# A change to a kernel

A Trainium2 kernel in Tile. Each change is traced through the code before it is run; then its result is given, and at the end why.

## The inputs

From the reference program:

~~~python
D_MODEL = 2048
BATCH = 1
SEQ = 256
DEPTH = 2
N_A = DEPTH // 2
N_B = DEPTH - N_A
N_HEADS = 16
HEAD_DIM = D_MODEL // N_HEADS
CONV_WIDTH = 3
D_FF = 4 * D_MODEL
BLOCK_Q = 128
NORM_EPS = 1e-6
kernel_name = "yoco_shortconv_stickbreaking_sandwich"
_drawn_inputs = setup_inputs
def setup_inputs(seed: int = 0) -> dict:
    key = jax.random.key(seed)
    ks = jax.random.split(key, 16)
    D = D_MODEL
    f32 = jnp.float32
    def nrm(k, shape, fan_in):
        return jax.random.normal(k, shape, f32) * (fan_in ** -0.5)
    def gain(k, shape):
        return 1.0 + 0.02 * jax.random.normal(k, shape, f32)
    return {
        "x": jax.random.normal(ks[0], (BATCH, SEQ, D), f32),
        "a_w_in": nrm(ks[1], (N_A, D, 3 * D), D),
        "a_conv_w": nrm(ks[2], (N_A, CONV_WIDTH, D), CONV_WIDTH),
        "a_w_out": nrm(ks[3], (N_A, D, D), D),
        "kv_norm_g": gain(ks[4], (D,)),
        "w_kv": nrm(ks[5], (D, 2 * D), D),
        "b_w_q": nrm(ks[6], (N_B, D, D), D),
        "b_w_o": nrm(ks[7], (N_B, D, D), D),
        "mix_pre_g": gain(ks[8], (DEPTH, D)),
        "mix_post_g": gain(ks[9], (DEPTH, D)),
        "mlp_pre_g": gain(ks[10], (DEPTH, D)),
        "mlp_post_g": gain(ks[11], (DEPTH, D)),
        "mlp_w_up": nrm(ks[12], (DEPTH, D, D_FF), D),
        "mlp_w_down": nrm(ks[13], (DEPTH, D_FF, D), D_FF),
    }
def setup_inputs(seed=0):
    import zlib
    import numpy as np
    out = dict(_drawn_inputs(seed))
    spreads = {}
    factors = {'kv_norm_g': 17.354, 'mix_post_g': 2.961, 'mlp_pre_g': 3.238, 'mlp_post_g': 3.686}
    for name, (base, spread) in spreads.items():
        noise = np.random.default_rng([zlib.crc32(name.encode()), seed]).standard_normal(out[name].shape)
        drawn = base * np.exp(spread * noise) if base else spread * noise
        out[name] = __import__('jax').numpy.asarray(drawn.astype(out[name].dtype))
    for name, factor in factors.items():
        out[name] = (out[name] * factor).astype(out[name].dtype)
    return out
~~~

## The kernel

This version passes the check below. Parts that the changes do not touch are left out, as marked.

~~~python
import numpy as np
import concourse.bass as bass
import concourse.tile as tile
from concourse import mybir
from concourse._compat import with_exitstack
F32 = mybir.dt.float32
F32R = mybir.dt.float32r
AF = mybir.ActivationFunctionType
ALU = mybir.AluOpType
P = 128
D = 2048
T = 256
NB = T // P
# ... lines 14 to 17 left out
LEAD = 6
CH = 8
CW = CH * P
HALF = CW // 2
EDGE = 4
# ... lines 23 to 31 stand in the diff
G_MIX0, G_KV, G_MIX1, G_C0, G_C1, G_C2, G_MLP0, G_MLP1 = range(8)
NG = 8
B_POST0, B_MPOST0, B_POST1, B_MPOST1 = range(4)
# ... lines 35 to 41 stand in the diff
        return View(self, [(a, b)], lambda t: t[:, a:b])
    def view(self, spans, ap):
        return View(self, spans, ap)
class View:
    def __init__(self, buf, spans, ap):
        self.buf, self.spans, self.ap = buf, spans, ap
    def w(self):
        return self.ap(self.buf.tile)
    def r(self):
        t = self.ap(self.buf.tile)
        return t.bitcast(F32) if self.buf.dt == F32R else t
    def as3(self, pattern, **sizes):
        return View(self.buf, self.spans, lambda t: self.ap(t).rearrange(pattern, **sizes))
    def bc(self, n):
        return View(self.buf, self.spans, lambda t: self.ap(t).unsqueeze(1).to_broadcast([P, n, self.spans[0][1] - self.spans[0][0]]))
    def on(self, f):
        return View(self.buf, self.spans, lambda t: f(self.ap(t)))
# ... lines 59 to 65 stand in the diff
    def __init__(self, slots):
        self.slots = slots
        self.tasks = []
        self.clock = 0.0
        self.banks = [None] * 8
        self.fifo = {c: [] for c in slots}
# ... lines 72 to 77 stand in the diff
        t.start = t.end = None
        for v in reads:
            b = v.buf
# ... lines 81 to 83 left out
            if not b.home:
                b.reads += [(p, q, t) for p, q in v.spans]
            b.users.append(t)
        for b in own:
# ... lines 88 to 93 stand in the diff
                for p, q in v.spans:
                    for a, z, w in b.writes + b.reads:
                        if a < q and p < z:
                            t.preds.add(w)
            for p, q in v.spans:
                b.writes = [e for e in b.writes if not (p <= e[0] and e[1] <= q)]
                b.reads = [e for e in b.reads if not (p <= e[0] and e[1] <= q)]
# ... lines 101 to 111 stand in the diff
        return t
    def _own(self, b, t):
        b.owner = t
        t.allocs.append(b)
        if b.bank is not None:
# ... lines 117 to 122 stand in the diff
    def place(self):
        tasks, sem = self.tasks, self.SEM
        for t in reversed(tasks):
            d = t.ideal if t.eng == "PE" and not t.side else (t.due if t.due is not None else t.ideal + 25.0)
# ... lines 127 to 133 stand in the diff
        for t in tasks:
            for b in t.allocs:
                live[b] = len(set(b.users))
        turn = {c: 0 for c in self.slots}
        ready = {e: [] for e in ("PE", "DVE", "ACT", "SP", "POOL")}
# ... lines 139 to 149 left out
        table = None
        def slot_time(t):
# ... lines 152 to 158 left out
            at = 0.0
            for c, n in need.items():
                if len(free[c]) < n:
# ... lines 162 to 167 stand in the diff
                if e == "PE":
                    cands = [t for t in lst if t.side]
                    if nxt < len(main) and main[nxt].left == 0:
# ... lines 171 to 221 left out
            for x in t.succs:
                x.left -= 1
                lat = sem if x.eng != e or t.kb else 0.0
                if x.eng == "PE" and x.side:
# ... lines 226 to 239 stand in the diff
                if not live[b] and b.bank is None and b.cls is not None:
                    free[b.cls].append((last_use[b] + sem, b.slot))
# ... lines 242 to 255 left out
def seven(stage, i, q, j):
    if stage == "up":
        return UP_SEVEN if (q, j) != (0, 0) else ()
# ... lines 259 to 266 stand in the diff
    nc = tc.nc
    ctx.enter_context(tc.manual_schedule(engines=None))
    const = ctx.enter_context(tc.tile_pool(name="const", bufs=1))
    pages = ctx.enter_context(tc.tile_pool(name="pages", bufs=1))
    psum = ctx.enter_context(tc.tile_pool(name="ps", bufs=1, space=bass.MemoryType.PSUM))
    plan = Plan(SLOTS)
    def home(shape, dt, name):
        b = Buf(None, shape, dt, name)
        b.home = True
        b.tile = const.tile(shape, dt, name=name)
        return b
    def page(cls, shape, dt, name):
        return Buf(cls, shape, dt, name)
    def bank(i, name):
        return Buf("ps", [P, 512], F32, name, bank=i)
# ... lines 282 to 284 left out
    ones = home([P, P], F32, "ones")
    later = home([P, P], F32, "later")
    causal = home([P, P], F32, "causal")
# ... lines 288 to 293 stand in the diff
    used = [0]
    def g(i, k):
        return gv.view([(i * KD + k, i * KD + k + 1)], lambda t: t[:, i, k : k + 1])
# ... lines 297 to 300 left out
    def sub(v, a, b):
        lo = v.spans[0][0]
        return v.buf.col(lo + a, lo + b)
# ... lines 304 to 311 left out
    def act(out_, in_, func, scale=1.0, bias=0.0, accum=None, **kw):
# ... lines 313 to 322 left out
    def tt(out_, a, b, op, **kw):
        return plan.task(
            "DVE", dve(width(out_)), lambda: nc.vector.tensor_tensor(out_.w(), a.r(), b.r(), op=op),
            [a, b], [out_], **kw
        )
    def stt(out_, a, s, b, op0, op1, **kw):
        return plan.task(
            "DVE", dve(width(out_)) + 0.06,
            lambda: nc.vector.scalar_tensor_tensor(out_.w(), a.r(), val(s), b.r(), op0=op0, op1=op1),
            vs(a, s, b), [out_], **kw
        )
    def ts(out_, a, s0, s1, op0, op1=None, **kw):
        def fn():
            more = {"op1": op1} if op1 is not None else {}
            nc.vector.tensor_scalar(out_.w(), a.r(), val(s0), val(s1), op0=op0, **more)
        return plan.task("DVE", dve(width(out_), False), fn, vs(a, s0, s1), [out_], **kw)
# ... lines 339 to 342 left out
    def load(out_, src, **kw):
        return plan.task("SP", 0.06, lambda: nc.sync.dma_start(out_.w(), src), [], [out_], kb=width(out_) * 0.5, **kw)
    def load_add(out_, src, **kw):
        return plan.task(
            "POOL", 1.2, lambda: nc.gpsimd.dma_start(out_.w(), src, accum_op=ALU.add), [out_], [out_],
            kb=width(out_), **kw
        )
    def store(dst, v, **kw):
        return plan.task("SP", 0.06, lambda: nc.sync.dma_start(dst, v.r()), [v], [], kb=width(v) * 0.5, **kw)
    def mm(out_, lhsT, rhs, dur, start=True, stop=True, side=False, skip=False, **kw):
        return plan.task(
            "PE", dur,
# ... lines 355 to 368 stand in the diff
    once("DVE", 0.1, lambda: nc.vector.memset(eps.tile[:], EPS), [eps.col()])
    once("DVE", 0.2, lambda: nc.vector.memset(mean.tile[:], 1.0 / D), [mean.col()])
# ... lines 371 to 382 left out
    def lower(lo, raw, hi, gain=None):
# ... lines 384 to 387 left out
    def raw_page(name):
        return page("raw", [P, CW], F32, name)
    def split(raw, name, a=0, b=CW, parts=1, gains=None):
        hi, lo = page("hi", [P, CW], F32R, "h" + name), page("lo", [P, CW], F32R, "l" + name)
        n = (b - a) // parts
        for j in range(parts):
            c = (a + j * n, a + (j + 1) * n)
            gain = gains[j] if gains else None
            act(hi.col(*c), raw.col(*c), AF.Copy, scale=1.0 if gain is None else gain)
            lower(lo.col(*c), raw.col(*c), hi.col(*c), gain)
        return hi, lo
    def chunk(w, c, name, parts=1, gains=None):
        raw = raw_page("r" + name)
# ... lines 401 to 403 left out
        return split(raw, name, parts=parts, gains=gains)
# ... lines 405 to 408 left out
    def blk(X, k, i, b):
        o = at4(k % 4, i, b)
        return X[k // 4].view([(o, o + P)], lambda t: t[:, k % 4, i, b, :])
    def both(X, k, i):
        o = at4(k % 4, i)
        return X[k // 4].view([(o, o + NB * P)], lambda t: t[:, k % 4, i, :, :])
# ... lines 415 to 454 stand in the diff
                nc.tensor.matmul(
                    ps.w(), a.w(), w.w(), start=first and j == 0, stop=last and j == 2, skip_group_check=skip
                )
        plan.task("PE", PROD, fn, [xh, xl, hi, lo] + ([] if first else [ps]), [ps])
    class Group:
        def __init__(self, name, w, base, n, X, banks, evict, ks=1, gains=None, XS=None, sevens=(), seeds=None, qbanks=None, start=None):
# ... lines 461 to 464 left out
        def acc(self, b, c):
            if (b, c) not in self.ps:
                self.ps[b, c] = bank(self.banks[b][c], f"acc{b}{c}")
                if self.seeds is not None:
                    act(self.ps[b, c].col(), self.seeds[b][c], AF.Copy)
                    self.begun.add((b, c))
            return self.ps[b, c]
# ... lines 472 to 481 left out
        def half(self, b, c, i, last):
            hi, lo = self.parts(i)
            ps = self.acc(b, c)
            for k in range(self.ks):
                a = (k if self.ks == 2 else c) * HALF
                kk = i * self.ks + k
                product(
                    ps.col(), blk(self.X, kk, 0, b), blk(self.X, kk, 1, b), hi.col(a, a + HALF), lo.col(a, a + HALF),
                    self.first((b, c)), last and k == self.ks - 1, self.seeds is not None or bool(self.sevens),
                )
        def unit(self, b, i, last=False):
            for c in range(len(self.banks[b])):
# ... lines 494 to 517 stand in the diff
            def s(f):
                return form(self.XS, j, 0, f), form(self.XS, j, 1, f)
            def q(i):
                if i not in self.qs:
                    self.qs[i] = bank(self.qbanks[i], f"q{i}")
                return self.qs[i].col()
            def prod(ps, key, xs, part, half):
                hi, lo = part
                c = slice(half * HALF, (half + 1) * HALF)
# ... lines 527 to 541 stand in the diff
            lastseven = [j for j in order if j in self.sevens][-1]
            for b in range(NB):
# ... lines 544 to 570 left out
        def finish(self, b, c):
            self.evict(b, c, self.ps.pop((b, c)).col())
# ... lines 573 to 602 left out
    def run(groups, enter=False, leave=False):
# ... lines 604 to 612 left out
        for gr, i in units[first:last]:
            if i == 0 and gr.start is not None:
                gr.start()
            for b in range(NB):
                gr.unit(b, i, i == gr.n - 1)
            if i == gr.n - 1:
                for b, c in gr.order_out():
# ... lines 620 to 630 stand in the diff
        def __init__(self, name, post, src, dst, gain=None, tbanks=(0, 1), sevens=(), last=False, then=None):
            self.name, self.src, self.dst, self.gain, self.tbanks, self.sevens, self.last = name, src, dst, gain, tbanks, sevens, last
            self.post_row, self.turn, self.then = post, 0, then
            self.ss = [small(4) for _ in range(NB)]
            self.bias = [small() for _ in range(NB)]
            self.r = [small() for _ in range(NB)]
# ... lines 637 to 654 stand in the diff
            if scale is None:
                tt(mg.col(), ps, gp, ALU.mult, soon=1.0)
# ... lines 657 to 665 left out
        def finish(self, b):
# ... lines 667 to 669 left out
            for c in range(4):
                h = self.cols(self.h[b], c)
                stt(h, self.mg[b][c].col(), r, h, ALU.mult, ALU.add, soon=2.0 + c)
                if self.last:
                    store(rows512(self.dst, b, c), h, soon=3.0 + c)
# ... lines 675 to 712 stand in the diff
            r = self.hs[b]
            if self.gain is None:
                act(r, sub(s, 0, 1), AF.Sqrt, bias=eps.col(), scale=1.0 / D)
# ... lines 716 to 719 left out
    def convolution():
        rot = {"i": -1}
# ... lines 722 to 738 stand in the diff
        w = ws["in"]
        def load_x(q):
# ... lines 741 to 765 left out
        def enter(k):
            xp, gain = xpair[k // 2].col(k % 2 * T, (k % 2 + 1) * T).as3("p (b t) -> p b t", b=NB), g(G_MIX0, k)
# ... lines 768 to 778 left out
        def statistics():
            tt(acc.col(0, T), acc.col(0, T), acc.col(T, 2 * T), ALU.add)
            ps = bank(LEAD - 1, "ms")
            mm(ps.col(0, T), mean.col(), acc.col(0, T), 0.44)
            act(rstd, ps.col(0, T), AF.Sqrt, bias=eps.col())
            recip(rstd)
# ... lines 785 to 791 stand in the diff
            v = vring()
            tt(sub(v, 2, T + 2), sx, rstd2, ALU.mult)
            c = convs()
# ... lines 795 to 801 left out
            src = sb.as3("p (b t) -> p b t", b=NB)
# ... lines 803 to 806 left out
        pss = [next_bank("lead") for _ in range(LEAD)]
# ... lines 808 to 818 left out
        for i in range(LEAD // 3, KD):
            new = []
# ... lines 821 to 832 left out
    y = convolution()
    SETS = ([[0, 1], [2, 3]], [[4, 5], [6, 7]])
# ... lines 835 to 841 stand in the diff
        return SETS[s], qset(1 - s)
# ... lines 843 to 849 stand in the diff
                    n = 2 * j + c
                    if add is None:
                        st = page("c2", [P, 512], F32, "relu")
                        act(st.col(), ps, AF.Relu, soon=1.5)
                        st = st.col()
                    else:
# ... lines 856 to 862 stand in the diff
                    else:
                        act(r.col(), tr.col(), AF.Relu, soon=4.0)
# ... lines 865 to 867 left out
                    src = r.col().as3("p (k t) -> p k t", k=4)
                    act(piece(hid, n, 0, b), src, AF.Copy, soon=9.0)
                    tt(piece(hid, n, 1, b), src, piece(hid, n, 0, b), ALU.subtract, soon=10.0)
                    raws[b] = r
# ... lines 872 to 878 stand in the diff
                gr = Group(
                    f"u{i}{q}{j}", ws[f"up{i}{q}"], j * KD, KD, before.X, banks, up_evict(j, banks),
                    XS=before.XS, sevens=seven("up", i, q, j), qbanks=qb,
                )
                run([gr], enter=(q, j) == (0, 0))
            def down_evict(j):
                def evict(b, c, ps, add=None, op=None):
# ... lines 886 to 890 left out
                    to = part[j][b][c].col()
# ... lines 892 to 898 left out
            for j in range(2):
                banks, qb = next_set()
                seeds = None if q == 0 else [[part[j][b][c].col() for c in range(2)] for b in range(NB)]
                gr = Group(
                    f"d{i}{q}{j}", ws[f"dn{i}{q}"], j * KD, KD, hid, banks, down_evict(j),
                    XS=hidS, sevens=seven("dn", i, q, j), seeds=seeds, qbanks=qb,
# ... lines 905 to 911 stand in the diff
    def sublayer(norms, j):
        return lambda b, c, ps: norms.post(b, 2 * j + c, ps)
    mix0 = Norms("mix0", B_POST0, x, hs, gain=G_MLP0, sevens=UP_SEVEN)
    kv = Norms("kv", B_MPOST0, hs, hs)
    mix1 = Norms("mix1", B_POST1, hs, hs, gain=G_MLP1, sevens=UP_SEVEN)
    end = Norms("end", B_MPOST1, hs, out, last=True)
    def two_groups(name, w, X, norms):
        grs = []
# ... lines 920 to 926 stand in the diff
    run(outs, leave=True)
    mlp(0, mix0, kv)
    W3 = T + P
# ... lines 930 to 933 left out
    def abank(name):
        kind = "z" if name == "z" else "other"
        rot[kind] += 1
        return bank((4 if kind == "z" else 6) + rot[kind] % 2, name)
    A = {}
    chain = [None]
    def tabled(t):
        if chain[0] is not None and chain[0] not in t.preds:
            t.preds.add(chain[0])
            chain[0].succs.append(t)
        chain[0] = t
# ... lines 945 to 967 stand in the diff
            [(lo, lo + P), (lo + 2 * P, lo + 3 * P)],
            lambda t: t[:, lo : lo + W3].rearrange("p (a b) -> p a b", b=P)[:, 0:3:2, :],
        )
    cc = causal.view([(0, P)], lambda t: t[:].unsqueeze(1).to_broadcast([P, 2, P]))
    def scores(hd):
        z = bank(4 + hd % 2, "z")
        def fn():
            nc.tensor.matmul(z.tile[:, :T], kview(hd, 0, P).w(), qview(hd, 0, T).w(), start=True, stop=True)
# ... lines 976 to 999 stand in the diff
        def fn():
            nc.tensor.matmul(ex.tile[:], later_r.tile[:], first.w(), start=True, stop=False)
            nc.tensor.matmul(
                ex.tile[:].rearrange("p (a t) -> p a t", a=2)[:, :, P:], ones_r.tile[:],
                second.w().rearrange("p (a t) -> p a t", a=2), start=False, stop=True,
            )
# ... lines 1006 to 1018 stand in the diff
            nc.tensor.matmul(ot.tile[:, P:T], vv[1].w(), sub(a, T, W3).w(), start=False, stop=True)
        plan.task("PE", 0.68, fn, [a] + vv, [ot.col(0, T)], side=True)
# ... lines 1021 to 1041 stand in the diff
                then()
        return evict
    def slots(j):
# ... lines 1045 to 1047 left out
        for p in (a, b):
# ... lines 1049 to 1054 left out
            if p and p - 1 < NH // 4:
                for hd in pair(p - 1):
                    mixed(hd)
# ... lines 1058 to 1063 stand in the diff
    def values(j):
        banks = [[0, 1], [2, 3]] if j else [[4, 5], [6, 7]]
        return Group(f"v{j}", ws[f"v{j}"], 0, KD, kv.X, banks, lambda b, c, ps: keep_v(b, 2 * j + c, ps), gains=k_gains(G_KV, 1))
    groups = [values(0)]
    for j in range(4):
        for i, (kind, scale) in enumerate((("k", lambda b: kv.hs[b]), ("q", lambda b: rq[b]))):
            n = 2 * j + i
            banks = [[(2 * n + b) % 4] for b in range(NB)]
# ... lines 1072 to 1076 left out
    groups[1].start = to_attention
    groups.append(values(1))
# ... lines 1079 to 1088 stand in the diff
    mlp(1, mix1, end)
    plan.settle()
    plan.place()
    table = [None]
# ... lines 1093 to 1110 left out
    ks, ns = zip(*order)
# ... lines 1112 to 1115 left out
def banded(w, cols=CW, sevens=None):
# ... lines 1117 to 1120 left out
    for gi, pairs in enumerate(sevens or ()):
# ... lines 1122 to 1127 left out
def kernel(**inputs):
# ... lines 1129 to 1141 left out
    rows = [a["mix_post_g"][0], a["mlp_post_g"][0], a["mix_post_g"][1], a["mlp_post_g"][1]]
# ... lines 1143 to 1160 left out
    ap = {
        k: nc.dram_tensor(k, v.shape, _mybir.dt.from_np(v.dtype), kind="ExternalInput").ap()
        for k, v in arrays.items()
    }
    hs = nc.dram_tensor("hs", (T, D), _mybir.dt.float32, kind="Internal").ap()
# ... lines 1166 to 1172 left out
~~~

## The check

Each version is built for the chip and then run in the instruction-level simulator with its race detector on. The run must end, and the outputs must be finite and agree with the reference within bounds. A version can fail by a data race, a semaphore race, a deadlock, NaN or inf, wrong values, a read of memory that it has not written, or a refusal by the build. The simulator fills memory that was never written with NaN and refuses most reads of bytes that still belong to an earlier tile. Tile gives a tile its slot at its first write; tiles of one tag take their slots in the order in which the code first writes them, while other ready work may be reordered; a deadlock over slots is found when the kernel is built. The race detector takes semaphore waits and drains, with what follows from them, as order. Queue order serves between TensorE's matmuls and transposes, except in the row-tile case below; on another engine it does not order a compute instruction's write after an earlier compute instruction's read, whatever the distance. It also counts as data races, when nothing orders them, two engines on one PSUM bank and 32-partition quadrant, reads included; two matmuls from different row tiles of one tiling mode into one bank and quadrant; and two Pool instructions in which different Q7 cores both read or both write the same 16 partitions, the cores being counted from each operand's start partition. A wait on an engine's compute instruction covers its earlier compute instructions. Most reads of SBUF or PSUM bytes last written under another tensor's name are refused, padding included.

## Change 1, to the kernel above

~~~diff
--- before.py
+++ after.py
@@ -23,9 +23,10 @@
 FIRST = 2
 QUARTERS = FF // D
 PAIRS = KD // 2
-SLOTS = {"raw": 6, "hi": 6, "lo": 6, "x8": 12, "c2": 15}
+SLOTS = {"raw": 8, "r2": 2, "hi": 6, "lo": 6, "x8": 8, "x4": 6, "c2": 14}
 DMA_US = 0.0034
 PROD = 0.681
+LATER = 14.0
 TABLES = {AF.Sqrt: "sqrt_and_others", AF.Exp: "exp_and_others", AF.Ln: "natural_log"}
 IN_N = [j * KD + i for i in range(KD) for j in range(3)]
 IN_ORDER = [(k, n) for k in range(KD) for n in IN_N[:LEAD]] + [(k, n) for n in IN_N[LEAD:] for k in range(KD)]
@@ -35,7 +36,7 @@
 class Buf:
     def __init__(self, cls, shape, dt, name, bank=None):
         self.cls, self.shape, self.dt, self.name, self.bank = cls, shape, dt, name, bank
-        self.slot = self.tile = self.home = None
+        self.slot = self.tile = self.home = self.closed = None
         self.writes, self.reads, self.users, self.owner = [], [], [], None
     def col(self, a=0, b=None):
         b = self.shape[1] if b is None else b
@@ -59,7 +60,7 @@
 class Task:
     __slots__ = (
         "eng", "dur", "fn", "preds", "succs", "left", "est", "deadline", "allocs", "frees", "start", "end",
-        "seq", "kb", "table", "side", "due", "ideal",
+        "seq", "kb", "table", "side", "due", "ideal", "begun", "heirs",
     )
 class Plan:
     SEM = 0.18
@@ -72,6 +73,7 @@
     def task(self, eng, dur, fn, reads=(), writes=(), side=False, soon=None, kb=0.0, table=None, own=(), after=()):
         t = Task()
         t.eng, t.dur, t.fn, t.seq = eng, dur, fn, len(self.tasks)
+        t.begun, t.heirs = set(), []
         t.preds, t.succs, t.allocs, t.kb, t.table, t.side = set(after), [], [], kb, table, side
         t.due = self.clock + soon if soon is not None else None
         t.ideal = self.clock
@@ -88,6 +90,8 @@
             self._own(b, t)
         for v in writes:
             b = v.buf
+            if b.home and b.name == "dump":
+                continue
             if b.owner is None:
                 self._own(b, t)
             else:
@@ -101,11 +105,16 @@
                 b.writes.append((p, q, t))
             b.users.append(t)
         for v in (*reads, *writes):
+            assert not v.buf.closed, v.buf.name
             if v.buf.owner.__class__ is Task:
-                t.preds.add(v.buf.owner)
+                t.begun.add(v.buf.owner)
         t.preds.discard(t)
+        t.begun -= t.preds
+        t.begun.discard(t)
         for p in t.preds:
             p.succs.append(t)
+        for p in t.begun:
+            p.heirs.append(t)
         self.tasks.append(t)
         if eng == "PE":
             self.clock += dur
@@ -117,6 +126,7 @@
             old = self.banks[b.bank]
             if old is not None:
                 t.preds.update(old.users)
+                old.closed = True
             self.banks[b.bank] = b
         elif b.cls is not None:
             self.fifo[b.cls].append(b)
@@ -127,7 +137,7 @@
             for s in t.succs:
                 d = min(d, s.deadline - t.dur - sem)
             t.deadline = d
-            t.left = len(t.preds)
+            t.left = len(t.preds) + len(t.begun)
             t.est = 0.0
         free = {c: [(0.0, i) for i in range(n)] for c, n in self.slots.items()}
         live = {}
@@ -162,6 +172,14 @@
                     return None
                 at = max(at, free[c][n - 1][0])
             return at
+        def free_to_go(x):
+            lst = ready[x.eng]
+            i = len(lst)
+            if x.eng == "SP":
+                i = 0
+                while i < len(lst) and lst[i].deadline <= x.deadline:
+                    i += 1
+            lst.insert(i, x)
         while done < len(tasks):
             best = None
             for e, lst in ready.items():
@@ -226,14 +244,12 @@
                     lat += 0.35
                 x.est = max(x.est, t.end + lat)
                 if x.left == 0:
-                    lst = ready[x.eng]
-                    if x.eng == "SP":
-                        i = 0
-                        while i < len(lst) and lst[i].deadline <= x.deadline:
-                            i += 1
-                        lst.insert(i, x)
-                    else:
-                        lst.append(x)
+                    free_to_go(x)
+            for x in t.heirs:
+                x.left -= 1
+                x.est = max(x.est, s + 0.01)
+                if x.left == 0:
+                    free_to_go(x)
             for b in t.frees:
                 live[b] -= 1
                 last_use[b] = max(last_use.get(b, 0.0), t.end)
@@ -259,8 +275,8 @@
     if stage == "dn":
         return DN_SEVEN if (q, j) != (QUARTERS - 1, 1) else ()
     return ()
-UP_SEVEN = ()
-DN_SEVEN = ()
+UP_SEVEN = (0, 1, 2)
+DN_SEVEN = (0, 1, 2)
 SUMS_BY_DMA = ()
 @with_exitstack
 def trunk(ctx, tc, x, xT, vecs, rows, ws, hs, out):
@@ -288,6 +304,7 @@
     ident = home([P, P], F32, "ident")
     later_r = home([P, P], F32R, "later_r")
     ones_r = home([P, P], F32R, "ones_r")
+    dump = home([P, 512], F32, "dump")
     stats = home([P, 256], F32, "stats")
     stats.home = False
     stats.owner = True
@@ -355,14 +372,15 @@
             lambda: nc.tensor.matmul(out_.w(), lhsT.w(), rhs.w(), start=start, stop=stop, skip_group_check=skip),
             [lhsT, rhs] + ([] if start else [out_]), [out_], side=side, **kw
         )
-    def transposes(ps, src, n=4):
+    def transposes(tos, srcs):
         def fn():
-            for j in range(n):
+            for j, (to, src) in enumerate(zip(tos, srcs)):
                 nc.tensor.matmul(
-                    ps.w()[:, j * P : (j + 1) * P], src.r()[:, j * P : (j + 1) * P], ident.tile[:],
-                    is_transpose=True, start=j == 0, stop=True, skip_group_check=True,
+                    to.w(), src.r(), ident.tile[:], is_transpose=True, start=j == 0, stop=True, skip_group_check=True
                 )
-        return plan.task("PE", 0.109 * n, fn, [src, ident.col()], [ps], side=True)
+        return plan.task("PE", 0.109 * len(tos), fn, srcs + [ident.col()], tos, side=True)
+    def transposed(to, src):
+        transposes([to.col(j * P, (j + 1) * P) for j in range(4)], [sub(src, j * P, (j + 1) * P) for j in range(4)])
     def once(eng, dur, fn, writes, reads=()):
         return plan.task(eng, dur, fn, reads, writes)
     plan.task("ACT", 0.1, lambda: nc.scalar.dma_start(gv.tile[:], vecs.rearrange("p (g k) -> p g k", g=NG)), [], [gv.view([(0, NG * KD)], None)])
@@ -415,40 +433,31 @@
     def piece(X, c, i, b):
         return X[c].view([(at4(k, i, b), at4(k, i, b) + P) for k in range(4)], lambda t: t[:, :, i, b, :])
     FORM = {"s2": 0, "s4": 1, "s3": 2, "s1": 3}
-    def forms_tile(name):
-        return page("x8", [P, 2, 2, 4, P], F32R, name)
     def form(XS, j, i, f):
-        p, f = j % 2, FORM[f]
-        o = ((p * 2 + i) * 4 + f) * P
-        return XS[j // 2].view([(o, o + P)], lambda t: t[:, p, i, f, :])
-    def make_forms(XS, c, pairs, r0, r1, name):
+        o = (i * 4 + FORM[f]) * P
+        return XS[j].view([(o, o + P)], lambda t: t[:, i, FORM[f], :])
+    def make_forms(XS, pairs, r0, r1, name):
+        lo, n = pairs[0] % 2, len(pairs)
         def part(r, k):
-            lo = (pairs[0] % 2) * 2
-            n = len(pairs)
             return r.view(
-                [((lo + 2 * p + k) * P, (lo + 2 * p + k + 1) * P) for p in range(n)],
-                lambda t: t.rearrange("p (q k t) -> p q k t", k=2, t=P)[:, lo // 2 : lo // 2 + n, k, :],
+                [((lo + p) * 2 * P + k * P, (lo + p) * 2 * P + (k + 1) * P) for p in range(n)],
+                lambda t: t.rearrange("p (q k t) -> p q k t", k=2, t=P)[:, lo : lo + n, k, :],
             )
         a11, a12, a21, a22 = part(r0, 0), part(r0, 1), part(r1, 0), part(r1, 1)
         tt(a22, a21, a22, ALU.subtract)
         tt(a21, a21, a11, ALU.subtract)
         tt(a11, a11, a22, ALU.subtract)
         tt(a12, a12, a11, ALU.subtract)
-        XS[c] = forms_tile(name)
-        for r, f in ((r0, 0), (r1, 2)):
-            lo, n = pairs[0] % 2, len(pairs)
-            src = r.view(
-                [(lo * 2 * P, (lo + n) * 2 * P)], lambda t: t.rearrange("p (q k t) -> p q k t", k=2, t=P)[:, lo : lo + n]
-            )
-            hi, lw = [
-                XS[c].view(
-                    [(((lo + p) * 2 + i) * 4 * P + f * P, ((lo + p) * 2 + i) * 4 * P + (f + 2) * P) for p in range(n)],
-                    lambda t, i=i: t[:, lo : lo + n, i, f : f + 2, :],
-                )
-                for i in range(2)
-            ]
-            act(hi, src, AF.Copy)
-            tt(lw, src, hi, ALU.subtract)
+        for j in pairs:
+            XS[j] = page("x4", [P, 2, 4, P], F32R, f"{name}{j}")
+            for r, f in ((r0, 0), (r1, 2)):
+                src = r.col(j % 2 * 2 * P, (j % 2 + 1) * 2 * P).as3("p (k t) -> p k t", k=2)
+                hi, lw = [
+                    XS[j].view([((i * 4 + f) * P, (i * 4 + f + 2) * P)], lambda t, i=i, f=f: t[:, i, f : f + 2, :])
+                    for i in range(2)
+                ]
+                act(hi, src, AF.Copy)
+                tt(lw, src, hi, ALU.subtract)
     def product(ps, xh, xl, hi, lo, first, last, skip):
         def fn():
             for j, (a, w) in enumerate(((xh, hi), (xh, lo), (xl, hi))):
@@ -494,24 +503,21 @@
                 self.half(b, c, i, last)
         def seven(self, j, last):
             w, base = self.w, self.base + 2 * j
-            r0, r1, r2, r3 = [raw_page(f"r{self.name}{j}{z}") for z in "abcd"]
-            by_dma = j in SUMS_BY_DMA
-            load(r0.col(), w[base], own=(r0, r1, r2, r3))
-            if by_dma:
-                load(r1.col(0, HALF), w[base + 1][:, :HALF])
-                load(
-                    r2.view([(0, CW)], lambda t: t.rearrange("p (a n) -> p a n", a=2)),
-                    w[base + 1][:, HALF:].unsqueeze(1).to_broadcast([P, 2, HALF]),
-                )
-                load_add(r2.col(), w[base])
+            r0, r1, r2 = [raw_page(f"r{self.name}{j}{z}") for z in "abc"]
+            r3 = page("r2", [P, HALF], F32, f"r{self.name}{j}d")
+            load(r0.col(), w[base], own=(r0, r1, r2))
+            load(r1.col(), w[base + 1])
+            b11, b22, b21, b12 = r0.col(0, HALF), r0.col(HALF, CW), r1.col(0, HALF), r1.col(HALF, CW)
+            t1, t2, t3, t4 = r2.col(0, HALF), r2.col(HALF, CW), b12, r3.col()
+            if j in SUMS_BY_DMA:
+                load(t1, w[base + 1][:, HALF:])
+                load_add(t1, w[base][:, :HALF])
+                load_add(t3, w[base][:, HALF:])
             else:
-                load(r1.col(), w[base + 1])
-                tt(
-                    r2.view([(0, CW)], lambda t: t.rearrange("p (a n) -> p a n", a=2)),
-                    r1.col(HALF, CW).bc(2), r0.view([(0, CW)], lambda t: t.rearrange("p (a n) -> p a n", a=2)), ALU.add,
-                )
-            tt(r3.col(0, HALF), r2.col(0, HALF), r0.col(HALF, CW), ALU.add)
-            tt(r3.col(HALF, CW), r3.col(0, HALF), r1.col(0, HALF), ALU.add)
+                tt(t1, b12, b11, ALU.add)
+                tt(t3, b12, b22, ALU.add)
+            tt(t2, t1, b22, ALU.add)
+            tt(t4, t2, b21, ALU.add)
             X, k = self.X, 2 * j
             def a(b, q):
                 return blk(X, k + q, 0, b), blk(X, k + q, 1, b)
@@ -527,15 +533,15 @@
                 product(ps, *xs, hi.col(c.start, c.stop), lo.col(c.start, c.stop), self.first(key), last, True)
             x2 = split(r2, f"{self.name}{j}c")
             prod(q(5), "q5", s("s1"), x2, 0)
-            prod(q(7), "q7", s("s3"), x2, 1)
+            prod(q(6), "q6", s("s2"), x2, 1)
             x0 = split(r0, f"{self.name}{j}a")
             prod(q(1), "q1", a(0, 0), x0, 0)
             prod(self.acc(0, 1).col(), (0, 1), s("s4"), x0, 1)
-            x3 = split(r3, f"{self.name}{j}d")
-            prod(q(6), "q6", s("s2"), x3, 0)
-            prod(self.acc(1, 0).col(), (1, 0), a(1, 1), x3, 1)
-            x1 = split(r1, f"{self.name}{j}b", 0, HALF)
+            x1 = split(r1, f"{self.name}{j}b")
+            prod(q(7), "q7", s("s3"), x1, 1)
             prod(self.acc(0, 0).col(), (0, 0), a(0, 1), x1, 0)
+            x3 = split(r3, f"{self.name}{j}d", 0, HALF)
+            prod(self.acc(1, 0).col(), (1, 0), a(1, 1), x3, 0)
         def mixed(self):
             order = turns(self.sevens, PAIRS)
             self.qs = {}
@@ -620,11 +626,14 @@
                     gr.finish(b, c)
         if leave:
             gr = groups[-1]
-            for b in range(NB):
-                for c in range(2):
-                    for i in range(gr.n - EDGE, gr.n):
-                        gr.half(b, c, i, i == gr.n - 1)
-                    gr.finish(b, c)
+            for c in range(2):
+                for i in range(gr.n - EDGE, gr.n):
+                    gr.half(0, c, i, i == gr.n - 1)
+                gr.finish(0, c)
+            for i in range(gr.n - EDGE, gr.n):
+                gr.unit(1, i, i == gr.n - 1)
+            for c in range(2):
+                gr.finish(1, c)
     def rows512(ap, b, c):
         return ap[b * P : (b + 1) * P, c * 512 : (c + 1) * 512]
     class Norms:
@@ -637,18 +646,19 @@
             self.sq = [small(4) for _ in range(NB)]
             self.hs = [small() for _ in range(NB)]
             self.mg = [[None] * 4 for _ in range(NB)]
-            self.X, self.XS, self.raw = [None] * 4, [None] * 4, {}
+            self.X, self.XS, self.raw, self.tr = [None] * 4, {}, {}, {}
             self.h = None
         def prepare(self):
-            self.gpost = page("x8", [P, D], F32, "gpost")
-            load(self.gpost.col(), rows[self.post_row])
-            self.h = [page("x8", [P, D], F32, f"hh{b}") for b in range(NB)]
+            self.gpost = [page("x4", [P, CW], F32, "gpost") for _ in range(2)]
+            for z, t in enumerate(self.gpost):
+                load(t.col(), rows[self.post_row][:, z * CW : (z + 1) * CW])
+            self.h = [[page("x4", [P, CW], F32, f"hh{b}{z}") for z in range(2)] for b in range(NB)]
             for b in range(NB):
-                load(self.h[b].col(), self.src[b * P : (b + 1) * P, :])
+                for z, t in enumerate(self.h[b]):
+                    load(t.col(), self.src[b * P : (b + 1) * P, z * CW : (z + 1) * CW])
         def cols(self, t, c):
-            return t.col(c * 512, (c + 1) * 512)
+            return t[c // 2].col(c % 2 * 512, (c % 2 + 1) * 512)
         def post(self, b, c, ps, scale=None):
-            dump = page("c2", [P, 512], F32, "dump")
             mg = self.mg[b][c] = page("c2", [P, 512], F32, "mg")
             act(dump.col(), ps, AF.Square, scale=1.0 if scale is None else scale, accum=sub(self.ss[b], c, c + 1), soon=1.0)
             gp = self.cols(self.gpost, c)
@@ -675,38 +685,63 @@
                 else:
                     self.enter(b, c, h)
             if not self.last:
-                store(self.dst[b * P : (b + 1) * P, :], self.h[b].col(), soon=25.0)
+                for z, t in enumerate(self.h[b]):
+                    store(self.dst[b * P : (b + 1) * P, z * CW : (z + 1) * CW], t.col(), soon=25.0)
                 self.squares(b)
                 if b == NB - 1:
                     for c in sorted({j // 2 for j in self.sevens}):
-                        make_forms(self.XS, c, [j for j in self.sevens if j // 2 == c], self.raw[0, c], self.raw[1, c], "us")
+                        make_forms(self.XS, [j for j in self.sevens if j // 2 == c], self.raw[0, c], self.raw[1, c], "us")
         def enter(self, b, c, h):
             if self.X[c] is None:
                 self.X[c] = operand(f"u{c}")
-            ps = bank(self.tbanks[self.turn % len(self.tbanks)], "tr")
-            self.turn += 1
-            transposes(ps.col(), h)
             if any(j // 2 == c for j in self.sevens):
                 self.raw[b, c] = page("c2", [P, 512], F32, "uraw")
-            if self.gain is None:
-                src = ps.col().as3("p (k t) -> p k t", k=4)
-                act(piece(self.X, c, 0, b), src, AF.Copy)
-                tt(piece(self.X, c, 1, b), src, piece(self.X, c, 0, b), ALU.subtract)
+            def new():
+                self.turn += 1
+                return bank(self.tbanks[(self.turn - 1) % (len(self.tbanks) if b else 2)], "tr")
+            def turned(k, src, bs):
+                wide = len(bs) == NB
+                hi, lw = [both(self.X, k, i) if wide else blk(self.X, k, i, bs[0]) for i in range(2)]
+                src = src.as3("p (b t) -> p b t", b=NB) if wide else src
+                gain = g(self.gain, k)
+                act(hi, src, AF.Copy, scale=gain)
+                stt(lw, src, gain, hi, ALU.mult, ALU.subtract)
+            def raw(k, src, b):
+                if (b, c) in self.raw and k // 2 in self.sevens:
+                    act(self.raw[b, c].col(k % 4 * P, (k % 4 + 1) * P), src, AF.Copy, scale=g(self.gain, k), soon=20.0)
+            ks = range(4 * c, 4 * c + 4)
+            if c == 0 or self.gain is None:
+                ps = new()
+                transposes([ps.col(j * P, (j + 1) * P) for j in range(4)], [sub(h, j * P, (j + 1) * P) for j in range(4)])
+                if self.gain is None:
+                    src = ps.col().as3("p (k t) -> p k t", k=4)
+                    act(piece(self.X, c, 0, b), src, AF.Copy)
+                    tt(piece(self.X, c, 1, b), src, piece(self.X, c, 0, b), ALU.subtract)
+                    return
+                for k in ks:
+                    turned(k, ps.col(k % 4 * P, (k % 4 + 1) * P), (b,))
+                for k in ks:
+                    raw(k, ps.col(k % 4 * P, (k % 4 + 1) * P), b)
                 return
-            for k in range(4 * c, 4 * c + 4):
-                j = k % 4
-                src, gain = ps.col(j * P, (j + 1) * P), g(self.gain, k)
-                act(blk(self.X, k, 0, b), src, AF.Copy, scale=gain)
-                stt(blk(self.X, k, 1, b), src, gain, blk(self.X, k, 0, b), ALU.mult, ALU.subtract)
-            if (b, c) in self.raw:
-                for k in range(4 * c, 4 * c + 4):
-                    if k // 2 in self.sevens:
-                        j = k % 4
-                        act(self.raw[b, c].col(j * P, (j + 1) * P), ps.col(j * P, (j + 1) * P), AF.Copy, scale=g(self.gain, k), soon=4.0)
+            if b == 0:
+                self.wait = getattr(self, "wait", {})
+                self.wait[c] = h
+                return
+            pss = [new(), new()]
+            for z in range(2):
+                transposes(
+                    [pss[z].col((m * NB + e) * P, (m * NB + e + 1) * P) for m in range(2) for e in range(NB)],
+                    [sub((self.wait[c], h)[e], (2 * z + m) * P, (2 * z + m + 1) * P) for m in range(2) for e in range(NB)],
+                )
+                for m in range(2):
+                    turned(4 * c + 2 * z + m, pss[z].col(m * NB * P, (m + 1) * NB * P), (0, 1))
+            for k in ks:
+                for e in range(NB):
+                    o = (k % 2 * NB + e) * P
+                    raw(k, pss[k % 4 // 2].col(o, o + P), e)
         def squares(self, b):
             s = self.sq[b]
             for c in range(4):
-                dump = page("c2", [P, 512], F32, "dump")
                 act(dump.col(), self.cols(self.h[b], c), AF.Square, accum=sub(s, c, c + 1), soon=25.0)
             tt(sub(s, 0, 2), sub(s, 0, 2), sub(s, 2, 4), ALU.add)
             tt(sub(s, 0, 1), sub(s, 0, 1), sub(s, 1, 2), ALU.add)
@@ -722,17 +757,17 @@
         def next_bank(name):
             rot["i"] += 1
             return bank(rot["i"] % 8, name)
-        store_a, store_b, store_c = [page("x8", [P, D], F32, f"tmp{z}") for z in "abc"]
-        def ring(buf, base, n, cols):
+        stores = [page("x4", [P, CW], F32, f"tmp{z}") for z in range(5)]
+        def ring(places):
             at = {"i": -1}
             def take():
                 at["i"] += 1
-                o = base + at["i"] % n * cols
-                return buf.col(o, o + cols)
+                return places[at["i"] % len(places)]
             return take
-        sums, halves = ring(store_a, 0, LEAD + 2, T), ring(store_b, 0, 3, T)
-        convs, vring = ring(store_b, 3 * T, 2, T), ring(store_c, 0, 2, T + 2)
-        rstd, rstd2 = store_b.col(5 * T, 6 * T), store_b.col(6 * T, 7 * T)
+        quarter = [stores[z].col(q * T, (q + 1) * T) for z in range(4) for q in range(4)]
+        vplaces = [stores[4].col(z * (T + 2), (z + 1) * (T + 2)) for z in range(2)]
+        sums, halves, convs, vring = ring(quarter[:8]), ring(quarter[8:11]), ring(quarter[11:13]), ring(vplaces)
+        rstd, rstd2 = quarter[13], quarter[14]
         u = [operand(f"u{c}") for c in range(4)]
         acc = page("c2", [P, 2 * T], F32, "sumsq")
         xpair, wsplit = {}, {}
@@ -785,7 +820,7 @@
             tt(rstd2, rstd, rstd, ALU.mult)
             state["scale"] = True
         for o in (0, T + 2):
-            v = store_c.col(o, o + 2)
+            v = stores[4].col(o, o + 2)
             plan.task("DVE", 0.1, lambda v=v: nc.vector.memset(v.w(), 0.0), [], [v])
         def conv_tile(i, sx, sc, sb):
             tt(sx, sx, sc, ALU.mult)
@@ -835,7 +870,7 @@
     def qset(s):
         (a, b), (c, d) = SETS[s]
         return {5: a, 7: b, 1: c, 6: d}
-    side = {"set": 0}
+    side = {"set": 1}
     def next_set():
         s = side["set"]
         side["set"] = 1 - s
@@ -843,7 +878,7 @@
     def mlp(i, before, after):
         part = [[[None] * 2 for _ in range(NB)] for _ in range(2)]
         for q in range(QUARTERS):
-            hid, hidS, raws = [None] * 4, [None] * 4, {}
+            hid, hidS, raws = [None] * 4, {}, {}
             dn_sevens = sorted({p for j in range(2) for p in seven("dn", i, q, j)})
             def up_evict(j, banks):
                 def evict(b, c, ps, add=None, op=None):
@@ -856,7 +891,7 @@
                         st = add
                         tt(st, ps, add, op, soon=1.5)
                     tr = bank(banks[b][c], "tr")
-                    transposes(tr.col(), st)
+                    transposed(tr, st)
                     r = page("c2", [P, 512], F32, "hid")
                     if add is None:
                         act(r.col(), tr.col(), AF.Square, soon=4.0)
@@ -872,7 +907,7 @@
                     if b == NB - 1:
                         pairs = [p for p in dn_sevens if p // 2 == n]
                         if pairs:
-                            make_forms(hidS, n, pairs, raws[0], raws[1], "hs")
+                            make_forms(hidS, pairs, raws[0], raws[1], "hs")
                 return evict
             for j in range(2):
                 banks, qb = next_set()
@@ -905,7 +940,7 @@
                 )
                 leave = (q, j) == (QUARTERS - 1, 1)
                 if leave:
-                    after.tbanks = [SETS[side["set"]][b][c] for b in range(2) for c in range(2)]
+                    after.tbanks = [banks[b][c] for b in range(NB) for c in range(2)]
                 if q == QUARTERS - 1 and j == 0:
                     after.prepare()
                 run([gr], leave=leave)
@@ -920,7 +955,7 @@
         for j in range(2):
             banks, _ = next_set()
             grs.append(Group(f"{name}{j}", w, j * KD, KD, X, banks, sublayer(norms, j)))
-        norms.tbanks = [SETS[side["set"]][b][c] for b in range(2) for c in range(2)]
+        norms.tbanks = [banks[b][c] for b in range(NB) for c in range(2)]
         return grs
     outs = two_groups("o", ws["out"], y, mix0)
     outs[0].start = mix0.prepare
@@ -945,23 +980,22 @@
         return t
     def to_attention():
         masks()
-        A["k"] = page("x8", [P, D], F32, "kT")
-        A["q"] = page("x8", [P, D], F32, "qT")
-        A["l"] = page("x8", [P, D], F32, "lb")
+        A["k"] = [page("x4", [P, CW], F32, "kT") for _ in range(2)]
+        A["q"] = page("x4", [P, CW], F32, "qT")
+        A["l"] = [page("x4", [P, CW], F32, "lb") for _ in range(3)] + [page("c2", [P, 512], F32, "lb") for _ in range(2)]
         A["g"] = page("x8", [P, D], F32R, "gone")
-        A["l2"] = [page("c2", [P, 512], F32, "lb") for _ in range(3)]
+        A["t"], A["m"] = [page("c2", [P, 512], F32, z) for z in ("tk", "lm")]
         for b in range(NB):
             r = small()
             ts(r, kv.hs[b], float(P) ** -0.5, None, ALU.mult)
             rq.append(r)
     def kview(hd, a, b):
-        o0 = (hd // 4) % 2 * 4 * T + hd % 4 * T
-        return A["k"].col(o0 + a, o0 + b)
+        return A["k"][(hd // 4) % 2].col(hd % 4 * T + a, hd % 4 * T + b)
     def qview(hd, a, b):
         return A["q"].col(hd % 4 * T + a, hd % 4 * T + b)
     def lb(hd):
         i = hd % 8
-        return A["l"].col(i * W3, (i + 1) * W3) if i < 5 else A["l2"][i - 5].col(0, W3)
+        return A["l"][i // 2].col(i % 2 * W3, (i % 2 + 1) * W3) if i < 6 else A["l"][i - 3].col(0, W3)
     def diagonal(v_):
         lo = v_.spans[0][0]
         return v_.buf.view(
@@ -976,24 +1010,24 @@
             nc.tensor.matmul(z.tile[:, T:W3], kview(hd, P, T).w(), qview(hd, P, T).w(), start=True, stop=True)
         plan.task("PE", 0.68, fn, [kview(hd, 0, T), qview(hd, 0, T)], [z.col(0, W3)], side=True)
         e = lb(hd)
-        act(e, z.col(0, W3), AF.Abs, soon=2.0)
-        tabled(act(e, e, AF.Exp, scale=-1.0, soon=3.0))
+        act(e, z.col(0, W3), AF.Abs, soon=LATER + 2.0)
+        tabled(act(e, e, AF.Exp, scale=-1.0, soon=LATER + 3.0))
         logs[hd] = z, e
     def log_sigmoids(hds):
         for hd in hds:
             z, e = logs[hd]
             zz = z.col(0, W3)
-            tabled(act(e, e, AF.Ln, bias=1.0, soon=4.0))
-            stt(e, zz, 0.0, e, ALU.min, ALU.subtract, soon=5.0)
-            lm = A["q"].col(3 * 512, 3 * 512 + W3)
-            tt(lm, e, zz, ALU.subtract, soon=6.0)
-            tt(diagonal(lm), diagonal(lm), cc, ALU.mult, soon=7.0)
+            tabled(act(e, e, AF.Ln, bias=1.0, soon=LATER + 4.0))
+            stt(e, zz, 0.0, e, ALU.min, ALU.subtract, soon=LATER + 5.0)
+            lm = A["m"].col(0, W3)
+            tt(lm, e, zz, ALU.subtract, soon=LATER + 6.0)
+            tt(diagonal(lm), diagonal(lm), cc, ALU.mult, soon=LATER + 7.0)
             f0 = hd % 2 * 512
             first, second = A["g"].col(f0, f0 + 512), A["g"].col(1024 + f0, 1024 + f0 + T)
             gone[hd] = first, second
             for part, src, n in ((first, sub(lm, 0, T), T), (second, sub(lm, T, W3), P)):
-                act(sub(part, 0, n), src, AF.Copy, soon=8.0)
-                tt(sub(part, n, 2 * n), src, sub(part, 0, n), ALU.subtract, soon=9.0)
+                act(sub(part, 0, n), src, AF.Copy, soon=LATER + 8.0)
+                tt(sub(part, n, 2 * n), src, sub(part, 0, n), ALU.subtract, soon=LATER + 9.0)
     def weights(hd):
         e, (first, second) = logs[hd][1], gone.pop(hd)
         ex, ey = abank("ex"), abank("ey")
@@ -1006,13 +1040,13 @@
             nc.tensor.matmul(ey.tile[:, :T], later_r.tile[:], second.w(), start=True, stop=True)
         plan.task("PE", 0.5, fn, [first, second, later_r.col(), ones_r.col()], [ex.col(), ey.col(0, T)], side=True)
         for a in range(2):
-            tt(sub(e, 0, T), sub(e, 0, T), ex.col(a * T, (a + 1) * T), ALU.add, soon=2.0)
-            tt(sub(e, T, W3), sub(e, T, W3), ey.col(a * P, (a + 1) * P), ALU.add, soon=3.0)
-        tabled(act(e, e, AF.Exp, soon=4.0))
-        tt(diagonal(e), diagonal(e), cc, ALU.mult, soon=5.0)
-    def mixed(hd):
+            tt(sub(e, 0, T), sub(e, 0, T), ex.col(a * T, (a + 1) * T), ALU.add, soon=LATER + 2.0)
+            tt(sub(e, T, W3), sub(e, T, W3), ey.col(a * P, (a + 1) * P), ALU.add, soon=LATER + 3.0)
+        tabled(act(e, e, AF.Exp, soon=LATER + 4.0))
+        tt(diagonal(e), diagonal(e), cc, ALU.mult, soon=LATER + 5.0)
+    def mixed(hd, at=None):
         a = logs.pop(hd)[1]
-        ot = abank("o")
+        ot = abank("o") if at is None else bank(at, "o")
         vv = [v[b][hd // 4].col(hd % 4 * P, (hd % 4 + 1) * P) for b in range(NB)]
         def fn():
             nc.tensor.matmul(ot.tile[:, :T], vv[0].w(), sub(a, 0, T).w(), start=True, stop=False)
@@ -1021,21 +1055,23 @@
         if o[hd // 4] is None:
             o[hd // 4] = operand("o4")
         src = ot.col(0, T).as3("p (b t) -> p b t", b=NB)
-        act(both(o, hd, 0), src, AF.Copy, soon=2.0)
-        tt(both(o, hd, 1), src, both(o, hd, 0), ALU.subtract, soon=3.0)
+        act(both(o, hd, 0), src, AF.Copy, soon=LATER + 2.0)
+        tt(both(o, hd, 1), src, both(o, hd, 0), ALU.subtract, soon=LATER + 3.0)
     def keep_v(b, c, ps):
         v[b][c] = page("c2", [P, 512], F32, "v")
-        act(v[b][c].col(), ps, AF.Copy, scale=kv.hs[b], soon=2.0)
+        if b == 0 or c < 2:
+            act(v[b][c].col(), ps, AF.Copy, scale=kv.hs[b], soon=2.0)
+        else:
+            ts(v[b][c].col(), ps, kv.hs[b], None, ALU.mult, soon=2.0)
     def heads_of(j, kind, scale, then=None):
         def evict(b, c, ps):
-            t = A["q"].col(2 * 512, 3 * 512)
+            t = A["t"].col()
             act(t, ps, AF.Copy, scale=scale(b), soon=1.0)
             tr = abank("tr")
-            transposes(tr.col(), t)
-            base = (j % 2 * 4 * T) if kind == "k" else 0
-            to = A[kind].view(
-                [(base + m * T + b * P, base + m * T + (b + 1) * P) for m in range(4)],
-                lambda s: s[:, base : base + 4 * T].rearrange("p (k t) -> p k t", k=4)[:, :, b * P : (b + 1) * P],
+            transposed(tr, t)
+            to = (A["k"][j % 2] if kind == "k" else A["q"]).view(
+                [(m * T + b * P, m * T + (b + 1) * P) for m in range(4)],
+                lambda s: s[:, :].rearrange("p (k t) -> p k t", k=4)[:, :, b * P : (b + 1) * P],
             )
             copy(to, tr.col().as3("p (k t) -> p k t", k=4), soon=2.5)
             if b == 1 and then:
@@ -1058,6 +1094,7 @@
         if j == 3:
             for hd in pair(b):
                 weights(hd)
+            tabled(plan.task("ACT", 0.05, lambda: None, table=TABLES[AF.Sqrt]))
             A["rest"] = [hd for p in range(NH // 4, NH // 2) for hd in pair(p)]
     def k_gains(i, tiles):
         return lambda c: [g(i, (c * tiles + m) % KD) for m in range(tiles)]
@@ -1079,10 +1116,10 @@
     def keep_v1(b, c, ps):
         keep_v(b, 2 + c, ps)
         if (b, c) == (1, 1):
-            for hd in A["rest"]:
-                mixed(hd)
+            for n, hd in enumerate(A["rest"]):
+                mixed(hd, 4 + n % 4)
     groups[-1].evict = keep_v1
-    side["set"] = 1
+    side["set"] = 0
     wos = two_groups("wo", ws["wo"], o, mix1)
     wos[0].start = mix1.prepare
     run(groups + wos, enter=True, leave=True)
~~~

### Trace

1. Hunks in order.
 - `SLOTS`: raw 6→8, new r2 (2), x8 12→8, new x4 (6), c2 15→14. Constant `LATER`.
 - `Buf.closed`, `Task.begun` and `Task.heirs`: the owner of a buffer becomes a "must have started" edge. `place` gets `free_to_go`.
 - `UP_SEVEN` and `DN_SEVEN` become (0, 1, 2), so the seven-product path is now live.
 - Home tile `dump`, whose writes the plan does not track.
 - `transposes(tos, srcs)` and `transposed`.
 - `form` and `make_forms`: one x4 page per pair.
 - `seven`: sums placed in r2, in half of r1, and in a 2 KiB r3.
 - `run` with `leave`: row block 0 finishes first.
 - `Norms`: `gpost` and `h` as x4 halves, wide transposes, `tbanks` on the last group's own banks.
 - Convolution rings on five x4 pages.
 - `side["set"]` starts at 1; it is 0 before `wos`.
 - Attention pages `A["k"]`, `A["q"]`, `A["l"]`, `A["t"]`, `A["m"]`; `mixed(hd, at)`; a table-only ACT task; half of `keep_v` moves to DVE.

2. Space. Old pages: 24+24+24+96+30 = 198 KiB. New: 32+4+24+24+64+24+28 = 200 KiB = 204800 B. `dump` adds 2048, giving 206848. The six [P,P] homes `ones`, `later`, `causal`, `ident`, `later_r`, `ones_r` add 3072, giving 209920. `stats` adds 1024, gv 8·16·4 = 512, mean 512 and eps about 32, giving about 212000 B. The Trainium skill's SBUF page gives about 208 KiB usable, which is 212992 B. About 1 KiB is left. The gv, mean and eps declarations are left out, so their sizes are inferred from their uses.

3. x8, eight slots of 8 KiB. Convolution: four `u` plus four y operands = 8. Out projection: y 4 plus mix0.X 4 = 8. MLP: X 4 plus hid 4 = 8. Leaving: hid 4 plus kv.X 4, since mix0.X ends with the last up group. Attention: kv.X 4, `A["g"]` 1, o0 and o1 make 7; would o2 and o3 make 9? They are first written in `for n, hd in enumerate(A["rest"])`, inside the last eviction of `values(1)`. Every matmul on kv.X precedes that and needs none of them, so kv.X can be freed. `A["g"]` ends with `weights`. No cycle.

4. x4, six slots. Convolution takes 5. `prepare` takes 2 `gpost` and 4 `h`. `make_forms` then needs three: two come from `gpost`, the third from an `h` after its store and `squares`, all traced earlier. In the MLP, us 3 plus hs 3 = 6; the next quarter's hs waits only for the previous down groups. At q=3, j=0 `after.prepare()` gets three slots from us, and the rest after d30's products, which do not read `h`. Attention: k 2 + q 1 + l 3 = 6, all of kv's `h` pages having been stored. mix1 waits for these, and its own `h` is needed only after `wos` has read o for row block 0. No cycle.

5. c2, fourteen. Norms: 8 mg plus uraw for c=0,1 and two b = 4, so 12. Attention: v 8, lb 2, t, m = 12. MLP: part 8 leaves 6 for relu, hid and the seven path's temporaries. Those temporaries are in left-out lines, so that count cannot be closed.

6. `seven`. Old: r2 = (b12+b11, b12+b22), r3 = (b12+b11+b22, that plus b21). New: t1 = b12+b11, t3 = b12+b22 in b12's place, t2 = t1+b22, t4 = t2+b21. t1 reads b12 before t3 overwrites it, in trace order and by the plan's overlap edges. Products: q5 with t1, q6 with r2's half 1 (t2), q7 with r1's half 1 (t3), acc(0,0) with b21, acc(1,0) with t4, q1 and acc(0,1) with r0. Each equals its old pairing. `split(r3, ..., 0, HALF)` stays inside r3's 512 columns.

7. Forms. For pair 2, lo = 0 and n = 1, so `part` reads columns 0..255 of the uraw for c=1. `raw` writes k=4 and k=5 because `k // 2 in self.sevens`, which is the same 256 columns. Pairs 0 and 1 fill all 512. Page offset `(i*4+f)*P` in [P,2,4,P] reaches 1024 columns at most. No unwritten read. For hid, `raws` is keyed by b only, so it needs b=0 and b=1 of one c adjacent; `order_out` and the mixed tail are left out, and this stays open.

8. Wide transposes. For c=1, z=0, sources (m,e) go to columns (2m+e)·128, and `turned` reads columns m·256..+256 as (b t), matching `both`. `raw` uses `(k % 2 * NB + e) * P` in bank `k % 4 // 2`: k=5 is m=1, z=0, correct. The first transpose has start and clears the bank's bits; the four outputs cover all 512 columns. The stt has one PSUM input.

9. Does `assert not v.buf.closed` fire? In `leave`, both halves of b=0 are evicted before `Norms.finish(0)`; `new()` with b=0 uses only `tbanks[0]` and `[1]`, b=0's own banks. Block 1's banks stay open through `gr.unit(1, ...)`. With gain, turn is 1 entering b=1, so banks [1], [2], [3] and so on follow, after all evictions. For kv, four turns at b=0 use [0],[1],[0],[1]. It does not fire here.

10. Sets. out: set 1 then 0, `tbanks` 0-3; u00 takes set 1 (4-7). Sixteen MLP groups end on set 0, so kv transposes in 0-3 while `values(0)` uses 4-7. `values(1)` uses 0-3, the rest of `mixed` 4-7, wo0 0-3, wo1 4-7. mix1 then transposes in 4-7 while u00 is on 0-3. Seeded down groups need set bits: their banks were last written in full by transposes or q products, so the seeds accumulate, as the Trainium skill's PSUM page requires.

11. `begun`. `t.left = len(t.preds) + len(t.begun)`, with decrements through succs and heirs, balances even when `tabled` adds a pred later. An heir's start is after the owner's start, so issue order keeps ownership first. Data order comes from the overlap edges, and Tile derives the real waits. `s` in `place` is set in left-out lines.

12. `dump`: only ACT writes it and nothing reads it; it is one const tile, so Tile tracks the rewrites. Its owner is None, so neither new loop trips.

13. Attention details. `lb`: i<6 gives pages 0-2 with 2·384 = 768 ≤ 1024; i=6,7 map to entries 3 and 4. All heads 8-15 are distinct. `ts` on PSUM with a [P,1] scalar is legal on DVE. The table-only task touches no memory.

14. DRAM `hs`: could a later `prepare` load before the half stores? All six x4 slots are reused by us and hs (or by k, q, l) in between, so those `h` pages must have been stored first.

15. No printed line fails. The riskiest new access is the pair-2 uraw read, closed by `k // 2 in self.sevens` writing exactly those columns. What remains open is unseen: the mixed tail with its c2 pages and order, and a space margin near 1 KiB. The forecast is a pass.

Verdict before the run: it passes the check (chance of passing: 77 in 100).

### Result

The version passed the check. It also gave the right result on a Trainium2 chip.

## Why change 1 passed

A near version deadlocked:

~~~text
DeadlockException: Deadlock detected!
Tile tr_9293 (needed by I-9294, InstMatmult from kernel.py::376) is waiting for a slot of tag 'b2' of pool 'ps' (bufs=1); all of that tag's slots are held by acc10_8905.
Tile rv012_9360 (needed by I-9361, InstDMACopy from kernel.py::359) is waiting for a slot of tag 'raw7' of pool 'pages' (bufs=1); all of that tag's slots are held by rv04_9139.
If the tiles on a line above must be live at the same time, raise bufs= for their tag or give some of them another tag.
  line 1202, in kernel: with _tile.TileContext(nc) as tc:
~~~

From that version to this one:

~~~diff
--- before.py
+++ after.py
@@ -37,5 +37,5 @@
     def __init__(self, cls, shape, dt, name, bank=None):
         self.cls, self.shape, self.dt, self.name, self.bank = cls, shape, dt, name, bank
-        self.slot = self.tile = self.home = None
+        self.slot = self.tile = self.home = self.closed = None
         self.writes, self.reads, self.users, self.owner = [], [], [], None
     def col(self, a=0, b=None):
@@ -106,4 +106,5 @@
             b.users.append(t)
         for v in (*reads, *writes):
+            assert not v.buf.closed, v.buf.name
             if v.buf.owner.__class__ is Task:
                 t.begun.add(v.buf.owner)
@@ -126,4 +127,5 @@
             if old is not None:
                 t.preds.update(old.users)
+                old.closed = True
             self.banks[b.bank] = b
         elif b.cls is not None:
@@ -697,5 +699,5 @@
             def new():
                 self.turn += 1
-                return bank(self.tbanks[(self.turn - 1) % len(self.tbanks)], "tr")
+                return bank(self.tbanks[(self.turn - 1) % (len(self.tbanks) if b else 2)], "tr")
             def turned(k, src, bs):
                 wide = len(bs) == NB
~~~

The place most likely to break is the kv transposes during `leave`, because this change makes `after.tbanks = [banks[b][c] for b in range(NB) for c in range(2)]`, the last down group's own banks. The sixteen groups of `mlp(0, mix0, kv)` end on set 0, so `tbanks` is 0, 1, 2, 3. Block 0 is evicted first, while block 1 still accumulates in banks 2 and 3.

`kv` has no gain, so it calls `new()` four times at b=0. The near version took `% len(self.tbanks)`, giving 0, 1, 2, 3: the third transpose claimed bank 2 before block 1's remaining `gr.unit(1, ...)` matmuls were traced. Its message names that pair: `tr_9293` waits for `b2`, held by `acc10_8905`. The `raw7` line, with two pages of the `v0` group, is likely the stall behind it.

In this version `(len(self.tbanks) if b else 2)` gives 0, 1, 0, 1 at b=0, which are block 0's evicted banks; at b=1 all four are free. The kernel before the change used `SETS[side["set"]]`, the other set, so no accumulator stood there. The rule, one live tile per bank with bufs=1, comes from the code and the message.

The trace in hindsight. The forecast was right. Step 9 decided it: "four turns at b=0 use [0],[1],[0],[1]" names the line's effect on exactly the norm that deadlocked in the near version, and step 10 gives the sets that place it in banks 0-3. The recount of 200 KiB, of the nine x8 pages and of the seven products agrees with the code. One count in step 1 is false: `if b == 0 or c < 2` keeps six of the eight `keep_v` copies on ACT, so a quarter of them, not half, moves to DVE; nothing later rests on it.

Step 2 rests on inferred sizes for gv, mean and eps. Step 5 leaves the c2 count open and step 7 leaves the order of `raws` open, both on left-out lines. The pass settles that the pages fit, that no slot deadlock arises there, and that the forms are right.

To carry over. When transposes move onto the banks of the group that is being evicted, list the banks taken per row block, for the caller with the most transposes, and check that each was evicted before that point in the code's order.
